# A change to a kernel

A Trainium2 kernel in raw Bass. Each change is traced through the code before it is run; then its result is given, and at the end why.

## The inputs

From the reference program:

~~~python
D_MODEL = 1024
BATCH = 1
SEQ = 256
DEPTH = 1
DEC_BATCH = 8
DEC_SEQ = 8
PAST_LEN = 2048
PAGE_SIZE = 128
MIX_WIDTH = D_MODEL
ATTN_WIDTH = MIX_WIDTH // 2
CONV_CH = MIX_WIDTH - ATTN_WIDTH
N_HEADS = 8
HEAD_DIM = ATTN_WIDTH // N_HEADS
MOBA_BLOCK = 256
MOBA_TOPK = 3
Q_CHUNK = 32
CONV_K = 31
GN_GROUPS = 8
D_FF = ((8 * D_MODEL // 3 + 255) // 256) * 256
DEEPNORM_ALPHA = (2.0 * DEPTH) ** 0.25
DEEPNORM_BETA = (8.0 * DEPTH) ** -0.25
LN_EPS = 1e-5
NEG_INF = -1e30
kernel_name = 'hymba_moba_conformer_macaron_decoder_step'
_drawn_inputs = setup_inputs
def setup_inputs(seed: int = 0) -> dict:
    key = jax.random.key(seed)
    ks = jax.random.split(key, 32)
    n_pages = PAST_LEN // PAGE_SIZE
    n_pool = (DEC_BATCH * n_pages * 5) // 4
    f32 = jnp.float32
    def nrm(k, shape, s):
        return jax.random.normal(k, shape, f32) * s
    w_in = nrm(ks[8], (DEPTH, D_MODEL, 3 * ATTN_WIDTH + 2 * CONV_CH), D_MODEL ** -0.5)
    w_in = w_in.at[:, :, 2 * ATTN_WIDTH:3 * ATTN_WIDTH].multiply(DEEPNORM_BETA)
    page_table = jax.random.permutation(ks[5], n_pool)[:DEC_BATCH * n_pages].reshape(DEC_BATCH, n_pages).astype(jnp.int32)
    return {
        'x_prompt': nrm(ks[0], (BATCH, SEQ, D_MODEL), 1.0),
        'x_sample': nrm(ks[1], (DEC_BATCH, DEC_SEQ, D_MODEL), 1.0),
        'cache_k': nrm(ks[2], (DEPTH, n_pool, N_HEADS, PAGE_SIZE, HEAD_DIM), 1.0),
        'cache_v': nrm(ks[3], (DEPTH, n_pool, N_HEADS, PAGE_SIZE, HEAD_DIM), 1.0),
        'state_conv': nrm(ks[4], (DEPTH, DEC_BATCH, CONV_K - 1, CONV_CH), 1.0),
        'page_table': page_table,
        'c_prompt': nrm(ks[6], (BATCH, D_MODEL), 1.0),
        'c_sample': nrm(ks[7], (DEC_BATCH, D_MODEL), 1.0),
        'w_ada': nrm(ks[9], (DEPTH, D_MODEL, 9 * D_MODEL), D_MODEL ** -0.5),
        'b_ada': nrm(ks[10], (DEPTH, 9 * D_MODEL), 0.02),
        'ffn1_wg': nrm(ks[11], (DEPTH, D_MODEL, D_FF), D_MODEL ** -0.5),
        'ffn1_wu': nrm(ks[12], (DEPTH, D_MODEL, D_FF), D_MODEL ** -0.5),
        'ffn1_wd': nrm(ks[13], (DEPTH, D_FF, D_MODEL), D_FF ** -0.5 * DEEPNORM_BETA),
        'w_in': w_in,
        'w_dw': nrm(ks[14], (DEPTH, CONV_K, CONV_CH), CONV_K ** -0.5),
        'b_dw': nrm(ks[15], (DEPTH, CONV_CH), 0.02),
        'gn_g': 1.0 + nrm(ks[16], (DEPTH, CONV_CH), 0.05),
        'gn_b': nrm(ks[17], (DEPTH, CONV_CH), 0.02),
        'beta_attn': 1.0 + nrm(ks[18], (DEPTH, ATTN_WIDTH), 0.05),
        'beta_conv': 1.0 + nrm(ks[19], (DEPTH, CONV_CH), 0.05),
        'w_out': nrm(ks[20], (DEPTH, MIX_WIDTH, D_MODEL), MIX_WIDTH ** -0.5 * DEEPNORM_BETA),
        'ffn2_wg': nrm(ks[21], (DEPTH, D_MODEL, D_FF), D_MODEL ** -0.5),
        'ffn2_wu': nrm(ks[22], (DEPTH, D_MODEL, D_FF), D_MODEL ** -0.5),
        'ffn2_wd': nrm(ks[23], (DEPTH, D_FF, D_MODEL), D_FF ** -0.5 * DEEPNORM_BETA),
        'ln_g': 1.0 + nrm(ks[24], (DEPTH, 3, D_MODEL), 0.05),
        'ln_b': nrm(ks[25], (DEPTH, 3, D_MODEL), 0.02),
    }
def setup_inputs(seed=0):
    import zlib
    import numpy as np
    out = dict(_drawn_inputs(seed))
    spreads = {}
    factors = {'b_dw': 8.0, 'gn_g': 7.606, 'gn_b': 22.089, 'beta_attn': 64.0, 'beta_conv': 8.0}
    for name, (base, spread) in spreads.items():
        noise = np.random.default_rng([zlib.crc32(name.encode()), seed]).standard_normal(out[name].shape)
        drawn = base * np.exp(spread * noise) if base else spread * noise
        out[name] = __import__('jax').numpy.asarray(drawn.astype(out[name].dtype))
    for name, factor in factors.items():
        out[name] = (out[name] * factor).astype(out[name].dtype)
    return out
~~~

## The kernel

This version passes the check below. Parts that the changes do not touch are left out, as marked.

~~~python
from contextlib import ExitStack
import numpy as np
import concourse.bass as bass
from concourse import mybir
F32 = mybir.dt.float32
F32R = mybir.dt.float32r
I32 = mybir.dt.int32
U32 = mybir.dt.uint32
ALU = mybir.AluOpType
ACT = mybir.ActivationFunctionType
AX = mybir.AxisListType.X
AXY = mybir.AxisListType.XY
P = 128
D = 1024
NCH = D // P
SEQ = 256
DB, DT = 8, 8
NS = DB * DT
T = SEQ + NS
# ... lines 20 to 22 left out
CC = 512
NCC = CC // P
TAPS = 31
ST = TAPS - 1
PAST, PAGE, BLK = 2048, 128, 256
# ... lines 28 to 38 left out
CB = ST + SEQ + DB * (ST + DT)
# ... lines 40 to 55 left out
def constants():
# ... lines 57 to 75 left out
    c[:, C_RC:C_RC + 8] = m[:, None] * (BLK * np.arange(8)[None, :] - PAST + (r - t)[:, None])
# ... lines 77 to 86 left out
    c[:, C_GOUT:C_GOUT + P] = p[:, None] % QG == col[None, :] // 64
    return c
UP1, DN1, WIN, WOUT, UP2, DN2 = (0, 8, 22), (22, 30, 12), (34, 42, 10), (44, 50, 4), (48, 54, 22), (70, 76, 12)
# ... lines 90 to 95 stand in the diff
ADA_ORDER = [0, 4, 1, 5, 2, 6, 3, 7]
DN_CHUNKS = (8, 8, 6)
DN_LEAD = ((4,), (5,), (6, 7), (8, 9), (10, 11), ())
# ... lines 99 to 160 left out
def build(nc, i, o):
    es = ExitStack()
    with es:
        def sb(name, shape, dt=F32, stack=es):
            return stack.enter_context(nc.sbuf_tensor(name, shape, dt))
        def sem(name):
            return es.enter_context(nc.semaphore(name))
        bank = es.enter_context(nc.psum_tensor("bank", [P, 8, 512], F32))
        con = sb("con", [P, C_N])
        xT = sb("xT", [P, NCH, T])
        yT = sb("yT", [P, NCH, T])
# ... lines 172 to 186 left out
        par2 = sb("par2", [P, 20])
        dwT = sb("dwT", [P, TAPS * NCC])
# ... lines 189 to 203 left out
        with ExitStack() as scope:
            uT = sb("uT", [P, 12, T], F32, scope)
            cbuf = sb("cbuf", [P, NCC, CB], F32, scope)
# ... lines 207 to 213 left out
            gsum = sb("gsum", [P, 2, 2, 8], F32, scope)
# ... lines 215 to 219 left out
            ebase = sb("ebase", [P, 2, 8], F32, scope)
# ... lines 221 to 230 left out
        s_two = (s_even[:, 0:PAST + 2 * NS].rearrange("p (b c) -> p b c", b=2), s_odd[:, :, :])
        sflat = s_odd[:, :, :].rearrange("p b c -> p (b c)")
        strow = pT[0:4 * ST, 0:2 * CC].rearrange("p (g c) -> p g c", g=2)
        ksam = sflat[0:NS, 768:768 + AW]
        cout = sflat[0:ST, 1280:1280 + CC]
# ... lines 236 to 241 left out
        gsam = rows[:, 0, :].rearrange("p (c k) -> p c k", c=NCC)
# ... lines 243 to 253 left out
        def bank_keys(half):
            return bank[:, 2 * half:2 * half + 2, :].rearrange("p b (x q n) -> p (b x) q n", x=2, q=2)
        ident = con[:, C_ID:C_ID + P]
# ... lines 257 to 262 stand in the diff
        w_hi, w_lo, w_used, ada_used = sem("w_hi"), sem("w_lo"), sem("w_used"), sem("ada_used")
        ada_in = [sem("ada_in0"), sem("ada_in1")]
        wo_in = [sem("wo_in0"), sem("wo_in1")]
        par_t, x_t, c_zero, c_silu, par_ready, x_in = (sem(n) for n in ("par_t", "x_t", "c_zero", "c_silu", "par_ready", "x_in"))
        ada_row, ada_t, ada_out = (sem(n) for n in ("ada_row", "ada_t", "ada_out"))
        m_ready, mh_ready, ml_ready, ax_ready, y_ready = (sem(n) for n in ("m_ready", "mh_ready", "ml_ready", "ax_ready", "y_ready"))
        shift_ready, xs_ready, mean_ready, yc_ready, sq_ready, sqsum_step, var_ready, std_ready, xn_ready, x_ready = (
            sem(n) for n in ("shift_ready", "xs_ready", "mean_ready", "yc_ready", "sq_ready", "sqsum_step", "var_ready", "std_ready",
                             "xn_ready", "x_ready"))
        rest_ready, dsq_ready, vd_ready, yd_ready, nr_ready, spread_mm, xd_ready = (
            sem(n) for n in ("rest_ready", "dsq_ready", "vd_ready", "yd_ready", "nr_ready", "spread_mm", "xd_ready"))
        g_ready = [sem("g_ready1"), sem("g_ready2")]
        silu_ready = [sem("silu_ready1"), sem("silu_ready2")]
        u_ready = [sem("u_ready1"), sem("u_ready2")]
        h_ready = [sem("h_ready1"), sem("h_ready2")]
        hh_ready = [sem("hh_ready1"), sem("hh_ready2")]
        hl_ready = [sem("hl_ready1"), sem("hl_ready2")]
        n_ready = sem("n_ready")
        dve_step, act_step, pool_step = sem("dve_step"), sem("act_step"), sem("pool_step")
        win_mm, sig_ready, glu_ready, u_out = (sem(n) for n in ("win_mm", "sig_ready", "glu_ready", "u_out"))
        tok_t, tok_out, st_t, st_in, gl_t, gl_out = (sem(n) for n in ("tok_t", "tok_out", "st_t", "st_in", "gl_t", "gl_out"))
        pad_ready, conv_ready = sem("pad_ready"), sem("conv_ready")
        ps_mm, ps_ready, pmax_ready, pexp, pp_ready, pp_t, pp_out, pv_mm, pv_out = (
            sem(n) for n in ("ps_mm", "ps_ready", "pmax_ready", "pexp", "pp_ready", "pp_t", "pp_out", "pv_mm", "pv_out"))
        q_zero, q_ready = sem("q_zero"), sem("q_ready")
        gs_copy, gsum_ready, gate_mm, nmax_ready, swap_mm, rsum_mm, ri_ready = (
            sem(n) for n in ("gs_copy", "gsum_ready", "gate_mm", "nmax_ready", "swap_mm", "rsum_mm", "ri_ready"))
        kt_ready, kt_low, kt_high, k_used, s_evac, own_ready, eb_ready, ex_ready, pt_ready, pt_evac, v_used, av_evac = (
            sem(n) for n in ("kt_ready", "kt_low", "kt_high", "k_used", "s_evac", "own_ready", "eb_ready", "ex_ready",
                             "pt_ready", "pt_evac", "v_used", "av_evac"))
        acc_ready, acc_evac, at_mm = sem("acc_ready"), sem("acc_evac"), sem("at_mm")
        conv_prompt, conv_sample = sem("conv_prompt"), sem("conv_sample")
        gm_mm, gc_ready, gq_ready, gv_mm, gs_ready, gx_ready, gy_ready = (
            sem(n) for n in ("gm_mm", "gc_ready", "gq_ready", "gv_mm", "gs_ready", "gx_ready", "gy_ready"))
        gr_ready, ge_mm = sem("gr_ready"), sem("ge_mm")
        ld_rows, centred = sem("ld_rows"), sem("centred")
        ysum_step = sem("ysum_step")
        mf_ready = sem("mf_ready")
        fold_step, fold_ready = sem("fold_step"), sem("fold_ready")
        out_t, out_row, stored = sem("out_t"), sem("out_row"), sem("stored")
        stored_early, stored_conv = sem("stored_early"), sem("stored_conv")
# ... lines 304 to 318 left out
        def page_numbers(b, engine=mybir.EngineType.SP):
# ... lines 320 to 333 left out
        def _(sp):
# ... lines 335 to 389 left out
            sp.dma_start(pages[:, :], i["page_table"].rearrange("b n -> (b n)").unsqueeze(0)).then_inc(ld_pages, 16)
            sp.dma_start(o["conv_sample_new"][0, :, 0:ST - DT, :], i["state_conv"][0, :, DT:ST, :]).then_inc(stored, 16)
# ... lines 392 to 398 left out
            def store_keys():
# ... lines 400 to 402 left out
                for b in range(DB):
                    sp.dma_start(o["k_sample_new"][0, b].rearrange("h t d -> t h d"),
                                 ksam[DT * b:DT * b + DT, :].rearrange("t (h d) -> t h d", h=NH)).then_inc(stored_early, 16)
            def store_conv():
                sp.wait_ge(gl_out, 2)
                for b in range(DB):
                    sp.dma_start(o["conv_sample_new"][0, b, ST - DT:ST, :], csam[DT * b:DT * b + DT, :]).then_inc(stored_conv, 16)
            def store_values():
                for pg in range(2):
                    sp.dma_start(o["v_prompt_new"][0, 0, pg].rearrange("h p d -> p h d"), vtok[:, pg, :].rearrange("p (h d) -> p h d", h=NH)).then_inc(stored, 16)
                for b in range(DB):
                    sp.dma_start(o["v_sample_new"][0, b].rearrange("h t d -> t h d"),
                                 vsam[DT * b:DT * b + DT, :].rearrange("t (h d) -> t h d", h=NH)).then_inc(stored, 16)
# ... lines 416 to 446 left out
            for dst, name in ((grow, "ln_g"), (brow, "ln_b")):
                sp.dma_start(dst, i[name][0, 2].unsqueeze(0).to_broadcast([P, D])).then_inc(ld_rows, 16)
            sp.wait_ge(w_lo, DN2[0] + 10)
            for dst, name in ((grow_s, "ln_g"), (brow_s, "ln_b")):
                for h in range(2):
                    sp.dma_start(dst[64 * h:64 * h + 64, :], i[name][0, 2, 512 * h:512 * h + 512].unsqueeze(0).to_broadcast([NS, D // 2])).then_inc(ld_rows, 16)
# ... lines 453 to 461 left out
            sp.wait_ge(stored, 16 * (1 + 6 + 2 + DB))
            sp.wait_ge(stored_conv, 16 * DB)
            sp.wait_ge(stored_early, 16 * N_EARLY)
        @block.gpsimd
        def _(pool):
            def y_sums(n):
                for q in range(1, 2 if n == 1 else 4):
# ... lines 469 to 471 left out
                    pool.tensor_tensor(tmp[:, 3, :], yT[:, 0, :] if q == 1 else tmp[:, 3, :], yT[:, q, :], ALU.add).then_inc(ysum_step, 1)
            def late_sum(n):
                pool.wait_ge(y_ready, 8 * n + 6)
                pool.wait_ge(shift_ready, n + 1)
                pool.tensor_tensor(tmp[:, 3, :], yT[:, 4, :], yT[:, 5, :], ALU.add).then_inc(ysum_step, 1)
            def square_sum(n, q):
# ... lines 478 to 480 left out
                pool.tensor_tensor(tmp[:, 2, :], tmp[:, 0, :] if q == 1 else tmp[:, 2, :], tmp[:, q % 2, :], ALU.add).then_inc(sqsum_step, 1)
# ... lines 482 to 487 left out
            def scale_x():
                pool.wait_ge(h_ready[0], 2)
                pool.tensor_scalar(xT[:, :, :], xT[:, :, :], ALPHA, None, ALU.mult).then_inc(ax_ready, 1)
# ... lines 491 to 493 left out
            for n, name in enumerate(("b_dw", "gn_g", "gn_b", "beta_attn", "beta_conv")):
                pool.dma_start(prow[4 * n:4 * n + 4, 1, :], i[name].rearrange("o (r f) -> (o r) f", f=P)).then_inc(ld_par, 16)
            pool.dma_start(prow[0:TAPS * NCC, 2, :], i["w_dw"].rearrange("o k (r f) -> (o k r) f", f=P)).then_inc(ld_par, 16)
            scale_x()
            pool.wait_ge(ada_out, FOLD)
            sc = adaT[:, :, :].rearrange("p (s k n) r -> p s k n r", s=3, k=3)[:, 1:3, 1]
            sh = adaT[:, :, :].rearrange("p (s k n) r -> p s k n r", s=3, k=3)[:, 1:3, 0]
            for n in range(2):
                pool.tensor_tensor(fold_g[:, n], sc[:, n], par1[:, 72 + 8 * n:80 + 8 * n].unsqueeze(2).to_broadcast([P, 8, 9]), ALU.mult)
                ins = pool.tensor_tensor(fold_b[:, n], sc[:, n], par1[:, 96 + 8 * n:104 + 8 * n].unsqueeze(2).to_broadcast([P, 8, 9]), ALU.mult)
            ins.then_inc(fold_step, 1)
            pool.wait_ge(fold_step, 1)
            for n in range(2):
                ins = pool.tensor_tensor(fold_b[:, n], fold_b[:, n], sh[:, n], ALU.add)
            ins.then_inc(fold_ready, 1)
            pool.tensor_scalar(par1[:, 72:88], par1[:, 72:88], ALPHA, None, ALU.mult)
            pool.tensor_scalar(par1[:, 96:112], par1[:, 96:112], ALPHA, None, ALU.mult).then_inc(fold_ready, 1)
            norm(0)
            pool.wait_ge(w_used, DN1[0] + DN1[2])
            pool.memset(cbuf[:, :, 0:ST], 0.0).then_inc(pad_ready, 1)
# ... lines 514 to 517 left out
            pool.wait_ge(x_ready, 8)
            steps = 0
            for c in range(1, NCC):
# ... lines 521 to 527 stand in the diff
                    pool.tensor_scalar(to[:, 0:SEQ], cbuf[:, c, k:k + SEQ], w, *more)
                    pool.tensor_scalar(to[:, SEQ:T].rearrange("p (b t) -> p b t", b=DB), sam[:, :, k:k + DT], w, *more).then_inc(pool_step, 1)
                    steps += 1
                    if k:
                        pool.wait_ge(pool_step, steps)
                        last = k == TAPS - 1
                        pool.tensor_tensor(acc_c, acc_c, to, ALU.add).then_inc(conv_ready if last else pool_step, 1)
                        steps += not last
# ... lines 536 to 539 left out
        def _(act):
# ... lines 541 to 568 left out
            def split_m(u):
                for n in mod_chunks(u):
                    act.wait_ge(m_ready, n + 1)
                    act.copy(mh[:, n, :], yT[:, n, :]).then_inc(mh_ready, 1)
# ... lines 573 to 616 left out
            def square(n, q):
# ... lines 618 to 623 left out
                act.activation(tmp[:, q % 2, :], yT[:, q, :], ACT.Square).then_inc(sq_ready, 1)
# ... lines 625 to 638 left out
            def next_x(n, q):
                at = 8 * n + q
                act.activation(xT[:, q, :], yT[:, q, :], ACT.Identity, scale=par1[:, 72 + at:73 + at], bias=par1[:, 96 + at:97 + at]).then_inc(x_ready, 1)
            def norm(n, first, meanwhile=lambda: None):
# ... lines 643 to 656 left out
                def rounded_samples(q0, q1):
                    act.wait_ge(m_ready, 8 + d + q1)
                    act.copy(mh[:, q0:q1, SEQ:T], uT[:, q0:q1, SEQ:T]).then_inc(mh_ready, q1 - q0)
# ... lines 660 to 678 left out
            def tokens_out(e):
                f = 256 * (e // 2)
                tok, sam = ((vtok, vsam), (ktok, ksam))[e % 2]
# ... lines 682 to 684 left out
                act.copy(sam[:, f:f + 256], bank[0:NS, 5, 0:256]).then_inc(tok_out, 1)
# ... lines 686 to 697 left out
            def glu_rows():
                act.wait_ge(gl_t, 1)
                act.copy(cout, bank[0:ST, 6, :]).then_inc(gl_out, 1)
# ... lines 701 to 713 left out
            def prompt_out(m):
                act.wait_ge(pv_mm, 2 * m + 2)
                act.copy(yT[:, m, 0:SEQ], bank[:, 5, 256:512]).then_inc(pv_out, 1)
            for u, b in enumerate(WIN_ORDER):
                for cc in range(2):
# ... lines 719 to 722 left out
                    if c >= 16:
                        act.wait_ge(x_ready, c - 15)
                        act.activation(yT[:, c - 16, :], src, ACT.Sigmoid).then_inc(sig_ready, 1)
# ... lines 726 to 740 left out
                    if slot == STATE_AT:
                        for g in range(2):
                            act.wait_ge(st_t, g + 1)
                            act.copy(cbuf[:, :, ST + SEQ + 4 * g * SB:ST + SEQ + 4 * (g + 1) * SB].rearrange("p c (b k) -> p c b k", b=4)[:, :, :, 0:ST],
                                     bank[:, 4 + g, 0:480].rearrange("p (c b k) -> p c b k", c=NCC, b=4)).then_inc(st_in, 1)
# ... lines 746 to 751 left out
            def last_heads(k):
# ... lines 753 to 758 left out
                if k == 2:
                    act.wait_ge(glu_ready, NCC)
                    act.copy(gsam.rearrange("p c (b t) -> p c b t", b=DB),
                             cbuf[:, :, ST + SEQ:CB].rearrange("p c (b k) -> p c b k", b=DB)[:, :, :, ST:SB]).then_inc(gs_copy, 1)
# ... lines 763 to 765 left out
            def keys_low(j, between={}):
# ... lines 767 to 771 left out
                for k in range(8):
# ... lines 773 to 784 left out
                        last_page(k - 1, numbers)
                    if k in between:
                        between[k]()
# ... lines 788 to 796 stand in the diff
                act.wait_ge(acc_ready, j + 1)
                act.wait_ge(ri_ready, j + 1)
                for b2 in range(2):
                    ins = act.mul(acc[:, b2, :], bank[:, 7, 256 * b2:256 * b2 + 256], ri[:, j % 2, b2:b2 + 1])
                ins.then_inc(acc_evac, 1)
            def probs_turned(j):
                for r in range(4):
                    act.wait_ge(pt_ready, 5 * j + r + 1)
                    act.copy(pT[:, 512 * r:512 * r + 512], bank[:, 4 + r % 2, :]).then_inc(pt_evac, 1)
                act.wait_ge(pt_ready, 5 * j + 5)
                act.copy(po[:, :], bank[0:NS, 6, 0:2 * P]).then_inc(pt_evac, 1)
            def attn_out(j):
                act.wait_ge(at_mm, j + 1)
                act.copy(yT[:, 0:NHP, SEQ + 2 * DT * j:SEQ + 2 * DT * (j + 1)].rearrange("p m (b t) -> p m b t", b=2),
                         bank[:, 7, 0:NS].rearrange("p (b m t) -> p m b t", b=2, m=NHP)).then_inc(av_evac, 1)
            def group_squares():
                act.wait_ge(stored_conv, 16 * DB)
                for c in range(NCC):
                    act.wait_ge(gc_ready, c + 1)
                    act.activation(tmp[:, c, :], yT[:, NCC + c, :], ACT.Square).then_inc(gq_ready, 1)
# ... lines 817 to 833 left out
            act.wait_ge(ge_mm, NCC)
            for c in range(NCC):
                act.wait_ge(gx_ready, c + 1)
                act.activation(tmp[:, c, :], yT[:, NCC + c, :], ACT.Silu, scale=par2[:, 4 + c:5 + c], bias=par2[:, 8 + c:9 + c]).then_inc(gy_ready, 1)
                act.wait_ge(gy_ready, c + 1)
                act.mul(mh[:, NCC + c, :], tmp[:, c, :], par2[:, 16 + c:17 + c]).then_inc(mh_ready, 1)
# ... lines 840 to 844 left out
            for c in range(NHP):
                act.mul(mh[:, c, :], yT[:, c, :], par2[:, 12 + c:13 + c]).then_inc(mh_ready, 1)
# ... lines 847 to 862 left out
        def _(dve):
# ... lines 864 to 878 left out
            dve.tensor_copy(dwT[:, :], bank[:, 1, 256:380]).then_inc(par_ready, 1)
# ... lines 880 to 882 left out
            def ada_turn(a, a_, b=6):
                dve.wait_ge(ada_t, a + 1)
                at = 2 * (ADA_ORDER[a] if isinstance(a, int) and a < len(ADA_ORDER) else a)
                dve.tensor_tensor(adaT[:, bass.ds(at, 2), :], bank[:, b + a_ % 2, 0:18].rearrange("p (c r) -> p c r", c=2),
                                  par1[:, bass.ds(at, 2)].unsqueeze(2).to_broadcast([P, 2, 9]), ALU.add).then_inc(ada_out, 1)
# ... lines 888 to 890 left out
            def samples(ap):
                return ap[:, SEQ:T].rearrange("p (b t) -> p b t", b=DB)
# ... lines 893 to 896 left out
            def modulate(sub, n):
                x, y = xT[:, n, :], yT[:, n, :]
                sc, sh = vec(sub, 1, n), vec(sub, 0, n)
                dve.tensor_scalar(y[:, 0:SEQ], x[:, 0:SEQ], sc[:, 0:1], sh[:, 0:1], ALU.mult, ALU.add)
                link(dve.tensor_tensor(samples(y), samples(x), per_seq(sc), ALU.mult))
                dve.tensor_tensor(samples(y), samples(y), per_seq(sh), ALU.add).then_inc(m_ready, 1)
# ... lines 903 to 905 left out
            def add_residual(sub, n, src, ready):
# ... lines 907 to 910 left out
                dve.tensor_tensor(samples(yT[:, n, :]), samples(yT[:, n, :]), samples(xT[:, n, :]), ALU.add).then_inc(y_ready, 1)
            def up(ffn, phase, down):
                sr, ur, hr, hhr, hlr = silu_ready[ffn], u_ready[ffn], h_ready[ffn], hh_ready[ffn], hl_ready[ffn]
                def body(pair, pair_):
# ... lines 915 to 924 left out
                    for cc in range(2):
# ... lines 926 to 929 left out
                        dve.tensor_tensor(tmp[:, 2 + cc, :], bank[:, 2 + cc, 0:T], tmp[:, cc, :], ALU.mult).then_inc(hr, 1)
# ... lines 931 to 939 left out
            def shift(n):
                sums = bank[:, NORM_BANKS[n][0]:NORM_BANKS[n][0] + 1, 0:T].to_broadcast([P, 2, T])
                dve.wait_ge(shift_ready, n + 1)
                for q in (0, 1):
                    y = yT[:, 2 * q:2 * q + 2, :]
                    dve.scalar_tensor_tensor(y, sums, -2.0, y, ALU.mult, ALU.add).then_inc(yc_ready, 1)
                for q in (2, 3):
                    x = xT[:, 2 * q:2 * q + 2, :]
                    dve.scalar_tensor_tensor(x, sums, -2.0, x, ALU.mult, ALU.add).then_inc(xs_ready, 1)
                dve.wait_ge(xs_ready, 2 * n + 2)
            def down(sub, phase, nxt, n0):
                dve.wait_ge(*((ax_ready, 1) if sub == 0 else (x_ready, 16)))
                for u in range(phase[2]):
                    nb, third = down_unit(u)
                    last = u == phase[2] - 1
# ... lines 955 to 962 left out
                    if third == 2:
                        for cc in range(2):
# ... lines 965 to 969 left out
                            if nxt is None and last and cc == 0:
                                dve.wait_ge(ysum_step, 4 * sub + 4)
                                dve.wait_ge(y_ready, 8 * sub + 7)
                                dve.tensor_tensor(tmp[:, 3, :], tmp[:, 3, :], yT[:, 6, :], ALU.add).then_inc(ysum_step, 1)
                                dve.wait_ge(sqsum_step, 5 * sub + 5)
                                dve.wait_ge(sq_ready, 8 * sub + 7)
                                dve.tensor_tensor(tmp[:, 2, :], tmp[:, 2, :], tmp[:, 0, :], ALU.add).then_inc(sqsum_step, 1)
            def norm(n, after=lambda: None):
# ... lines 978 to 992 left out
                def scale(q0, q1):
                    y = yT[:, q0:q1, :].rearrange("p c (g t) -> p c g t", g=2)
                    dve.wait_ge(yd_ready, 4 * n + q0 // 2 + 1)
                    dve.tensor_tensor(y, y, scales.unsqueeze(1).to_broadcast([P, q1 - q0, 2, NSPREAD]), ALU.mult).then_inc(xn_ready, q1 - q0)
                def samples_of(q0, q1):
# ... lines 998 to 1004 left out
                    dve.tensor_tensor(sample_part(uT), sample_part(uT), rows_of(fold_b), ALU.add).then_inc(m_ready, n_q)
# ... lines 1006 to 1034 left out
            dve.wait_ge(ada_out, 12)
            half_gate(0)
            down(0, DN1, WIN, 0)
# ... lines 1038 to 1057 stand in the diff
                    dve.wait_ge(pp_t, h - 2)
                sc = ps_[:, h % 3, :]
                dve.scalar_tensor_tensor(sc, con[:, C_REL:C_REL + 384], 2.0 ** -(h + 1), bank[:, 6, 0:384], ALU.mult, ALU.add).then_inc(ps_ready, 1)
                dve.wait_ge(ps_ready, h + 1)
                dve.tensor_reduce(pm[:, h % 3, 0:1], sc[:, 0:P], AX, ALU.max, negate=True)
                dve.tensor_reduce(pm[:, h % 3, 1:2], sc[:, P:3 * P], AX, ALU.max, negate=True).then_inc(pmax_ready, 1)
            def prompt_probs(h):
                dve.wait_ge(pexp, h + 1)
                link(dve.reciprocal(pr[:, h % 3, :], pz[:, h % 3, :]))
                dve.tensor_scalar(ps_[:, h % 3, 0:P], ps_[:, h % 3, 0:P], pr[:, h % 3, 0:1], None, ALU.mult)
                dve.tensor_scalar(ps_[:, h % 3, P:3 * P], ps_[:, h % 3, P:3 * P], pr[:, h % 3, 1:2], None, ALU.mult).then_inc(pp_ready, 1)
            for u, b in enumerate(WIN_ORDER):
                for cc in range(2):
# ... lines 1071 to 1075 left out
                    if win_kind(u) == 1:
# ... lines 1077 to 1080 left out
                        dve.tensor_tensor(cbuf[:, c, ST:ST + SEQ], src[:, 0:SEQ], yT[:, c, 0:SEQ], ALU.mult)
                        dve.tensor_tensor(cbuf[:, c, ST + SEQ:CB].rearrange("p (b k) -> p b k", b=DB)[:, :, ST:SB],
                                          samples(src), samples(yT[:, c, :]), ALU.mult).then_inc(glu_ready, 1)
                    if slot in (6, 8):
# ... lines 1085 to 1091 stand in the diff
                        prompt_scores(head_scored(slot))
            def score_chunk(j, g):
                b2, n = g // 2, 4 * (g % 2)
                dve.wait_ge(k_used, 8 * j + 2 * g + 2)
                if j == 1 and g == 0:
                    dve.wait_ge(stored_early, 16 * N_EARLY)
# ... lines 1098 to 1104 stand in the diff
            def keys_high(j, between={}):
                for k in range(8):
                    n = 8 * j + k
                    if n not in ACT_HIGH:
                        dve.wait_ge(kt_ready, 2 * n + 2)
                        if n >= 2:
                            dve.wait_ge(k_used, n - 1)
                        if n - 1 in ACT_HIGH:
                            dve.wait_ge(kt_high, n)
                        dve.tensor_copy(kT_view(k, 1), bank_keys(1)).then_inc(kt_high, 1)
                    if k in between:
                        between[k]()
                    if k % 2 == 0 and k:
                        score_chunk(j, k // 2 - 1)
            def own_added(j):
                s = s_two[j % 2]
                dve.wait_ge(own_ready, j + 1)
# ... lines 1122 to 1134 stand in the diff
                dve.tensor_reduce(top[:, 1:2, 8:9], s[:, 1:2, PAST // 2:], AX, ALU.max)
                for b2 in range(2):
                    ins = dve.max_index(gidx[:, b2, :], gmax[:, b2, :], gate[:, b2, :])
                link(ins)
                link(dve.tensor_copy(gidf[:, :, :], gidx[:, :, :]))
                for b2 in range(2):
                    ins = dve.tensor_tensor(hit[:, b2], con[:, C_IOTA:C_IOTA + 8].unsqueeze(2).to_broadcast([P, 8, 3]),
                                            gidf[:, b2, 0:3].unsqueeze(1).to_broadcast([P, 8, 3]), ALU.is_equal)
                link(ins)
                link(dve.tensor_reduce(ebase[:, :, :], hit[:, :, :, :], AX, ALU.add))
                link(dve.tensor_scalar(ebase[:, :, :], ebase[:, :, :], -1.0, -NEG, ALU.add, ALU.mult))
                link(dve.tensor_tensor(ebase[:, :, :], ebase[:, :, :], con[:, C_RC:C_RC + 8].unsqueeze(1).to_broadcast([P, 2, 8]), ALU.add))
                link(dve.tensor_tensor(top[:, :, 0:8], top[:, :, 0:8], ebase[:, :, :], ALU.add))
                dve.tensor_reduce(nmax[:, :], top, AX, ALU.max, negate=True).then_inc(nmax_ready, 1)
# ... lines 1149 to 1155 stand in the diff
            def sums_ready(j):
# ... lines 1157 to 1187 stand in the diff
                dve.wait_ge(ge_mm, c + 1)
                y = yT[:, NCC + c, :]
                dve.tensor_tensor(y, y, bank[:, c, 0:T], ALU.mult).then_inc(gx_ready, 1)
            def low_mix(n, src, at):
                c = MIX_ORDER[n]
                dve.wait_ge(mh_ready, 16 + n + 1)
                dve.scalar_tensor_tensor(ml[:, c, :], src, par2[:, at:at + 1], mh[:, c, :].bitcast(F32), ALU.mult, ALU.subtract).then_inc(ml_ready, 1)
            lo(WOUT, 0)
            for c in range(NCC):
                low_mix(c, tmp[:, c, :], 16 + c)
            lo(WOUT, 1)
            for c in range(NHP):
                low_mix(NCC + c, yT[:, c, :], 12 + c)
            dve.wait_ge(x_ready, 8)
            lo(WOUT, 2)
            for u in range(WOUT[2]):
# ... lines 1204 to 1206 left out
                for cc in range(2):
# ... lines 1208 to 1211 left out
                    if n == 3:
                        for q in (2, 3):
                            dve.wait_ge(ysum_step, 4 + q - 1)
                            dve.wait_ge(y_ready, 8 + q + 1)
                            dve.tensor_tensor(tmp[:, 3, :], tmp[:, 3, :], yT[:, q, :], ALU.add).then_inc(ysum_step, 1)
# ... lines 1217 to 1221 left out
            def centre_rows(n):
# ... lines 1223 to 1227 left out
                dve.scalar_tensor_tensor(yrow[:, tt, c], bank[:, OUT_BANKS[n], :], t_mean[:, tt:tt + 1], grow[:, c] if tt < 2 else grow_s,
                                         ALU.subtract, ALU.mult).then_inc(centred, 1)
            def scale_rows(n):
# ... lines 1231 to 1233 left out
                dve.scalar_tensor_tensor(yrow[:, tt, c], yrow[:, tt, c], t_inv[:, tt:tt + 1], brow[:, c] if tt < 2 else brow_s,
                                         ALU.mult, ALU.add).then_inc(out_row, 1)
# ... lines 1236 to 1248 left out
        def _(pe):
# ... lines 1250 to 1252 left out
            def turn_params():
# ... lines 1254 to 1256 left out
                pe.transpose(bank[:, 1, 256:380], prow[0:TAPS * NCC, 2, :], ident[0:124, 0:124]).then_inc(par_t, 1)
# ... lines 1258 to 1311 left out
            def products(targets, parts, ready, start=True, stop=True):
                for n, (kk, h_, l_) in enumerate(parts):
                    ready(n)
                    for b, slot, cc, done in targets:
                        c = slice(UC * kk + P * cc, UC * kk + P * cc + P)
                        last = stop and n == len(parts) - 1
# ... lines 1318 to 1422 left out
            def norm(n):
# ... lines 1424 to 1438 left out
                spread(rest, yT[:, 7, :], 2).then_inc(rest_ready, 1)
# ... lines 1440 to 1480 left out
            def turn_glu():
                pe.wait_ge(glu_ready, NCC)
# ... lines 1483 to 1547 left out
            def scores(j, k):
# ... lines 1549 to 1555 left out
                if k % 2 == 0:
# ... lines 1557 to 1560 left out
                    elif j:
                        pe.wait_ge(pt_evac, 5 * j)
# ... lines 1563 to 1565 left out
                        h = 2 * g4 + e
                        out = bank[QG * g4:QG * g4 + QG, 4 + g % 2, :].rearrange("p (i c n x) -> p i c x n", i=2, c=2, x=4)[:, :, k % 2]
                        ins = pe.matmul(out, qb[:, 2 * j + k // 4, h, :], keys[:, :, :, h, :], start=e == 0, stop=e == 1)
# ... lines 1569 to 1574 stand in the diff
                                        uT[:, NHP + g4, SEQ:T], start=True, stop=True)
                ins.then_inc(own_ready, 1)
            def pair_keys(j, between={}):
                for k in range(8):
                    raw_wait(keys_at(j, k))
                    turn_keys(j, k, 0)
# ... lines 1581 to 1587 stand in the diff
                scores(j, 7)
            def parities(ready, count, matrix, at, src, n, done):
                pe.wait_ge(ready, count)
                pe.matmul(bank[:, 6, at:at + n], con[:, matrix:matrix + P], src, start=True, stop=True).then_inc(done, 1)
            def gate_sum(j):
                parities(gsum_ready, j + 1, C_SUM, 256, gsum[:, j % 2].rearrange("p b n -> p (b n)"), 16, gate_mm)
# ... lines 1594 to 1599 stand in the diff
                pe.wait_ge(ex_ready, j + 1)
                if j == 0:
                    pe.wait_ge(s_evac, 8)
                for r in range(4):
                    if r >= 2:
                        pe.wait_ge(pt_evac, 5 * j + r - 1)
                    for x in range(4):
                        at = 512 * (r % 2) + 256 * (x % 2) + 128 * (x // 2)
# ... lines 1608 to 1613 stand in the diff
            def pair_values(j, between):
                if j:
                    pe.wait_ge(av_evac, j)
                for k in range(8):
# ... lines 1618 to 1623 stand in the diff
                        for g4 in range(NHP):
                            ins = pe.matmul(bank[QG * g4:QG * g4 + QG, 7, 256 * b2:256 * b2 + 256].rearrange("p (e f) -> p e f", e=2),
                                            pT[:, at + QG * g4:at + QG * g4 + QG], values[:, 2 * g4:2 * g4 + 2, P * i_:P * i_ + P],
                                            start=(c == 0 and i_ == 0), stop=False)
                    ins.then_inc(v_used, 1)
# ... lines 1629 to 1634 stand in the diff
                                            vsam[:, P * g4:P * g4 + P].rearrange("k (e d) -> k e d", e=2), start=False, stop=True)
                ins.then_inc(acc_ready, 1)
            def attn_turn(j):
                pe.wait_ge(acc_evac, j + 1)
                for b2 in range(2):
                    for e in range(2):
                        for r in range(2):
                            at = C_TURN + QG * (2 * e + r)
                            ins = pe.matmul(bank[64 * e:64 * e + 64, 7, QG * b2:QG * b2 + QG], acc[:, b2, HD * (2 * e + r):HD * (2 * e + r) + HD],
                                            con[:, at:at + QG], start=r == 0, stop=r == 1)
                ins.then_inc(at_mm, 1)
            for u in (8, 9):
# ... lines 1647 to 1663 stand in the diff
                pair_probs(j)
                attn_turn(j - 1)
            def group_means():
                pe.wait_ge(conv_prompt, TAPS)
                pe.wait_ge(conv_sample, TAPS)
                pe.wait_ge(conv_ready, NCC - 1)
                for c in range(NCC):
                    pe.matmul(bank[:, c, 0:T], gnones, yT[:, NCC + c, :], start=True, stop=True).then_inc(gm_mm, 1)
            def group_variances():
                for c in range(NCC):
# ... lines 1674 to 1676 left out
            def group_scales():
                pe.wait_ge(gr_ready, 1)
                for c in range(NCC):
                    pe.matmul(bank[:, c, 0:T], con[QG * c:QG * c + QG, C_GOUT:C_GOUT + P], tmp[QG * c:QG * c + QG, 1, :],
# ... lines 1681 to 1687 stand in the diff
                products(first[2 * u:2 * u + 2], m_parts(MIX_ORDER[c0:c1]), lambda n: pe.wait_ge(ml_ready, 16 + c0 + n + 1),
                         start=c0 == 0, stop=False)
            pair_values(3, {2: group_scales, 5: lambda: conv_half(0, 0, NCC), 6: lambda: conv_half(1, 0, 2)})
            conv_half(1, 2, 3)
            attn_turn(3)
            conv_half(1, 3, NCC)
            for u in range(2):
                products(first[2 * u:2 * u + 2], m_parts(MIX_ORDER[NCC:]), lambda n: pe.wait_ge(ml_ready, 16 + NCC + n + 1), start=False)
# ... lines 1696 to 1706 left out
            def token_sums(b, src, part):
                for tt in range(4):
                    to = bank[:, b + tt, 0:1] if tt < 2 else bank[64 * (tt - 2):64 * (tt - 2) + 64, b + 2, 0:1]
                    ins = pe.matmul(to, src[:, P * tt:P * tt + P] if tt < 2 else src[:, SEQ:T], lnones[:, 0:1], start=part == 0, stop=part == 1)
                return ins
            def turn_out(n):
                tt, half = OUT_GROUPS[n]
                for c in range(4):
                    if tt < 2:
                        ins = pe.transpose(bank[:, OUT_BANKS[n], P * c:P * c + P], yT[:, 4 * half + c, P * tt:P * tt + P], ident)
# ... lines 1717 to 1725 left out
            token_sums(0, yT[:, 7, :], 1).then_inc(rest_ready, 1)
# ... lines 1727 to 1743 left out
    arrays, ins, outs = {}, {}, {}
# ... lines 1745 to 1747 left out
        ins[name] = nc.dram_tensor(f"in_{name}", a.shape, mybir.dt.from_np(a.dtype), kind="ExternalInput").ap()
# ... lines 1749 to 1753 left out
~~~

## The check

Each version is built for the chip and then run in the instruction-level simulator with its race detector on. The run must end, and the outputs must be finite and agree with the reference within bounds. A version can fail by a data race, a semaphore race, a deadlock, NaN or inf, wrong values, a read of memory that it has not written, or a refusal by the build. The simulator fills memory that was never written with NaN and refuses most reads of bytes that still belong to an earlier tile.

## Change 1, to the kernel above

~~~diff
--- before.py
+++ after.py
@@ -90,6 +90,7 @@
 ADA0 = 8
 KVN, KV_RING = 64, 8
 ACT_HIGH = (8 + 2, 8 + 5)
+THIRD = 6
 ADAN = 9 * D // UC
 ADA_DN = ADAN - 6
 FOLD = 32
@@ -257,6 +258,7 @@
         lnones = con[:, C_LN:C_LN + P]
         gnones = con[:, C_GN:C_GN + P]
         ld_c, c_t, ld_ident = sem("ld_c"), sem("c_t"), sem("ld_ident")
+        own_moved, gate_moved, third_prompt, third_sample = sem("own_moved"), sem("gate_moved"), sem("third_prompt"), sem("third_sample")
         ld_con, ld_par, ld_x, ld_pages, ld_state = sem("ld_con"), sem("ld_par"), sem("ld_x"), sem("ld_pages"), sem("ld_state")
         raw_in = [sem(f"raw_in{k}") for k in range(RING)]
         kv_in = [sem(f"kv_in{k}") for k in range(KV_RING)]
@@ -521,7 +523,10 @@
                 pool.wait_ge(glu_ready, c + 1)
                 acc_c = yT[:, NCC + c, :]
                 sam = cbuf[:, c, ST + SEQ:CB].rearrange("p (b k) -> p b k", b=DB)
-                for k in range(TAPS):
+                if c == 3:
+                    pool.wait_ge(third_prompt, THIRD)
+                    pool.wait_ge(third_sample, THIRD)
+                for k in range(THIRD if c == 3 else 0, TAPS):
                     w = dwT[:, NCC * k + c:NCC * k + c + 1]
                     to = acc_c if k == 0 else tmp[:, k % 2, :]
                     more = (par2[:, c:c + 1], ALU.mult, ALU.add) if k == 0 else (None, ALU.mult)
@@ -788,9 +793,9 @@
                 if j:
                     last_page(7, numbers)
             def probs(j):
-                act.wait_ge(eb_ready, j + 1)
                 s = s_two[j % 2]
                 for b2 in range(2):
+                    act.wait_ge(eb_ready, 2 * j + b2 + 1)
                     ins = act.activation(s[:, b2, :], s[:, b2, :], ACT.Exp, bias=ebias[:, b2:b2 + 1], accum_out=rt[:, b2:b2 + 1])
                 ins.then_inc(ex_ready, 1)
             def acc_out(j):
@@ -1038,20 +1043,22 @@
             norm(0, lambda: lo(WIN, 2))
             dve.wait_ge(ada_out, ADAN)
             half_gate(2)
-            def conv_taps(first, last):
-                sum_c = yT[:, NCC, :]
+            def conv_taps(c, first, last, on_prompt, on_sample):
+                sum_c = yT[:, NCC + c, :]
                 for k in range(first, last):
-                    sam = cbuf[:, 0, ST + SEQ:CB].rearrange("p (b k) -> p b k", b=DB)[:, :, k:k + DT]
-                    w = dwT[:, NCC * k:NCC * k + 1]
+                    sam = cbuf[:, c, ST + SEQ:CB].rearrange("p (b k) -> p b k", b=DB)[:, :, k:k + DT]
+                    w = dwT[:, NCC * k + c:NCC * k + c + 1]
                     if k == 0:
                         dve.wait_ge(x_ready, 8)
-                        dve.tensor_scalar(sum_c[:, 0:SEQ], cbuf[:, 0, k:k + SEQ], w, par2[:, 0:1], ALU.mult, ALU.add).then_inc(conv_prompt, 1)
-                        dve.tensor_scalar(samples(sum_c), sam, w, par2[:, 0:1], ALU.mult, ALU.add).then_inc(conv_sample, 1)
+                        dve.tensor_scalar(sum_c[:, 0:SEQ], cbuf[:, c, k:k + SEQ], w, par2[:, c:c + 1], ALU.mult, ALU.add).then_inc(on_prompt, 1)
+                        dve.tensor_scalar(samples(sum_c), sam, w, par2[:, c:c + 1], ALU.mult, ALU.add).then_inc(on_sample, 1)
                     else:
-                        dve.wait_ge(conv_prompt, k)
-                        dve.scalar_tensor_tensor(sum_c[:, 0:SEQ], cbuf[:, 0, k:k + SEQ], w, sum_c[:, 0:SEQ], ALU.mult, ALU.add).then_inc(conv_prompt, 1)
-                        dve.wait_ge(conv_sample, k)
-                        dve.scalar_tensor_tensor(samples(sum_c), sam, w, samples(sum_c), ALU.mult, ALU.add).then_inc(conv_sample, 1)
+                        dve.wait_ge(on_prompt, k)
+                        dve.scalar_tensor_tensor(sum_c[:, 0:SEQ], cbuf[:, c, k:k + SEQ], w, sum_c[:, 0:SEQ], ALU.mult, ALU.add).then_inc(on_prompt, 1)
+                        dve.wait_ge(on_sample, k)
+                        dve.scalar_tensor_tensor(samples(sum_c), sam, w, samples(sum_c), ALU.mult, ALU.add).then_inc(on_sample, 1)
+            def first_taps(first, last):
+                conv_taps(0, first, last, conv_prompt, conv_sample)
             def prompt_scores(h):
                 dve.wait_ge(ps_mm, h + 1)
                 if h >= 3:
@@ -1085,7 +1092,7 @@
                         dve.wait_ge(glu_ready, 2)
                         dve.wait_ge(st_in, 2)
                         dve.wait_ge(pad_ready, 1)
-                        conv_taps(3 * slot - 18, 3 * slot - 12)
+                        first_taps(3 * slot - 18, 3 * slot - 12)
                     if head_scored(slot - 1) is not None:
                         prompt_probs(head_scored(slot - 1))
                     if head_scored(slot) is not None:
@@ -1098,7 +1105,9 @@
                 if j >= 2 and g == 0:
                     dve.wait_ge(pt_ready, 5 * (j - 1))
                 sbk, sc = bank[:, 4 + g % 2, :], s_two[j % 2][:, b2, P * n:P * n + 512]
-                dve.tensor_reduce(gsum[:, j % 2, b2, n:n + 4], sbk.rearrange("p (m x) -> p x m", x=4), AX, ALU.add)
+                ins = dve.tensor_reduce(gsum[:, j % 2, b2, n:n + 4], sbk.rearrange("p (m x) -> p x m", x=4), AX, ALU.add)
+                if g == 3:
+                    ins.then_inc(gsum_ready, 1)
                 dve.scalar_tensor_tensor(sc, con[:, C_POS:C_POS + 512], con[:, C_M:C_M + 1], sbk, ALU.mult, ALU.add).then_inc(s_evac, 1)
                 dve.wait_ge(s_evac, 4 * j + g + 1)
                 dve.tensor_reduce(bmax[:, j % 2, b2, n:n + 4], sc.rearrange("p (m x) -> p x m", x=4), AX, ALU.max)
@@ -1122,13 +1131,13 @@
                 for b2 in range(2):
                     ins = dve.tensor_tensor(s[:, b2, PAST // 2:], bank[:, 6, NS * b2:NS * b2 + NS],
                                             con[:, C_OWN + 56 - DT * (2 * j + b2):C_OWN + 56 - DT * (2 * j + b2) + NS], ALU.add)
-                ins.then_inc(gsum_ready, 1)
+                ins.then_inc(own_moved, 1)
             def blocks_chosen(j):
                 s, top = s_two[j % 2], bmax[:, j % 2]
-                dve.wait_ge(gsum_ready, j + 1)
+                dve.wait_ge(own_moved, j + 1)
                 dve.wait_ge(gate_mm, j + 1)
                 link(dve.tensor_copy(gate[:, :, :], bank[:, 6, 256:272].rearrange("p (b n) -> p b n", b=2)))
-                dve.tensor_reduce(top[:, 0:1, 8:9], s[:, 0:1, PAST // 2:], AX, ALU.max)
+                dve.tensor_reduce(top[:, 0:1, 8:9], s[:, 0:1, PAST // 2:], AX, ALU.max).then_inc(gate_moved, 1)
                 for b2 in range(2):
                     ins = dve.max(gmax[:, b2, :], gate[:, b2, :])
                 link(ins)
@@ -1149,7 +1158,8 @@
             def blocks_added(j, b2):
                 for g in range(2):
                     sc = s_two[j % 2][:, b2, 512 * g:512 * g + 512].rearrange("p (m x) -> p m x", x=4)
-                    dve.tensor_tensor(sc, sc, ebase[:, b2, 4 * g:4 * g + 4].unsqueeze(1).to_broadcast([P, P, 4]), ALU.add)
+                    ins = dve.tensor_tensor(sc, sc, ebase[:, b2, 4 * g:4 * g + 4].unsqueeze(1).to_broadcast([P, P, 4]), ALU.add)
+                return ins
             def bias_ready(j):
                 dve.wait_ge(swap_mm, j + 1)
                 dve.tensor_tensor(ebias[:, :], nmax[:, :], bank[:, 6, 288:290], ALU.min).then_inc(eb_ready, 1)
@@ -1157,31 +1167,38 @@
                 dve.wait_ge(rsum_mm, j + 1)
                 dve.reciprocal(ri[:, j % 2, :], bank[:, 6, 320:322]).then_inc(ri_ready, 1)
             def first_pair():
+                own_added(0)
                 score_chunk(0, 3)
-                own_added(0)
             def first_bias():
-                blocks_added(0, 1)
                 bias_ready(0)
+                blocks_added(0, 1).then_inc(eb_ready, 1)
             keys_high(0, {0: lambda: prompt_probs(7)})
-            keys_high(1, {0: first_pair, 1: lambda: blocks_chosen(0), 3: lambda: blocks_added(0, 0), 4: first_bias, 7: lambda: sums_ready(0)})
-            taps = (12, 12, 25, TAPS)
+            keys_high(1, {0: first_pair, 1: lambda: blocks_chosen(0), 3: lambda: blocks_added(0, 0), 4: first_bias, 6: lambda: own_added(1), 7: lambda: sums_ready(0)})
             for j in range(1, 4):
                 if j > 1:
-                    keys_high(j)
+                    between = {6: lambda: own_added(j)}
+                    if j == 2:
+                        for n, k in enumerate((1, 3, 5, 7)):
+                            between[k] = lambda n=n: first_taps(17 + n, 18 + n)
+                    keys_high(j, between)
                 score_chunk(j, 3)
-                own_added(j)
                 blocks_chosen(j)
-                for b2 in range(2):
-                    blocks_added(j, b2)
+                blocks_added(j, 0)
                 bias_ready(j)
-                if j == 3:
+                blocks_added(j, 1).then_inc(eb_ready, 1)
+                if j < 3:
+                    first_taps(*((12, 17), (21, 25))[j - 1])
+                else:
                     for c in range(NCC):
                         dve.wait_ge(gm_mm, c + 1)
                         y = yT[:, NCC + c, :]
                         dve.tensor_tensor(y, y, bank[:, c, 0:T], ALU.subtract).then_inc(gc_ready, 1)
                 sums_ready(j)
-                if j < 3:
-                    conv_taps(taps[j], taps[j + 1])
+                if j == 1:
+                    dve.wait_ge(glu_ready, NCC)
+                    conv_taps(3, 0, THIRD, third_prompt, third_sample)
+                if j == 2:
+                    first_taps(25, TAPS)
             dve.wait_ge(gs_ready, 1)
             dve.reciprocal(tmp[:, 1, :], tmp[:, 0, :]).then_inc(gr_ready, 1)
             for c in range(NCC):
@@ -1569,6 +1586,8 @@
                 ins.then_inc(k_used, 1)
             def own_scores(j):
                 pe.wait_ge(gl_out, 2)
+                if j == 1:
+                    pe.wait_ge(eb_ready, 1)
                 for b2 in range(2):
                     for g4 in range(NHP):
                         ins = pe.matmul(bank[QG * g4:QG * g4 + QG, 6, NS * b2:NS * b2 + NS], qo[:, 2 * j + b2, g4, :],
@@ -1581,7 +1600,7 @@
                     turn_keys(j, k, 1)
                     if k:
                         scores(j, k - 1)
-                    if k == 4 and j != 1:
+                    if k == (5 if j == 1 else 4):
                         own_scores(j)
                     if k in between:
                         between[k]()
@@ -1594,6 +1613,8 @@
             def max_swap(j):
                 parities(nmax_ready, j + 1, C_SWAP, 288, nmax[:, :], 2, swap_mm)
             def prob_sum(j):
+                if j == 0:
+                    pe.wait_ge(own_moved, 2)
                 parities(ex_ready, j + 1, C_SUM, 320, rt[:, :], 2, rsum_mm)
             def pair_probs(j):
                 s = s_two[j % 2]
@@ -1608,6 +1629,8 @@
                         ins = pe.transpose(bank[:, 4 + r % 2, P * x:P * x + P], s[:, r // 2, at:at + P], ident)
                     ins.then_inc(pt_ready, 1)
                 pe.wait_ge(ri_ready, j + 1)
+                if j == 0:
+                    pe.wait_ge(gate_moved, 2)
                 for b2 in range(2):
                     ins = pe.transpose(bank[0:NS, 6, P * b2:P * b2 + P], s[:, b2, PAST // 2:], ident)
                 ins.then_inc(pt_ready, 1)
@@ -1618,6 +1641,8 @@
                     c, b2 = k % 4, k // 4
                     kvi = values_at(j, k)
                     raw_wait(kvi)
+                    if k % 2 == 0:
+                        pe.wait_ge(pt_evac, 5 * j + k // 2 + 1)
                     values = kv_raw(kvi).rearrange("p (h f) -> p h f", h=NH)
                     for i_ in range(2):
                         at = P * (8 * b2 + 2 * c + i_)
@@ -1629,6 +1654,7 @@
                     if k in between:
                         between[k]()
                     if c == 3:
+                        pe.wait_ge(pt_evac, 5 * j + 5)
                         for g4 in range(NHP):
                             diagonal = bank[QG * g4:QG * g4 + QG, 7, 256 * b2:256 * b2 + 256].rearrange("p (a d) -> p a d", a=4)[:, 0:4:3, :]
                             ins = pe.matmul(diagonal, po[:, P * b2 + QG * g4:P * b2 + QG * g4 + QG],
@@ -1647,17 +1673,17 @@
                 for cc in range(2):
                     pe.wait_ge(*evacuated(u, cc))
             pair_keys(0, {0: lambda: prompt_steps(20), 1: lambda: prompt_steps(21), 2: lambda: prompt_steps(22), 3: turn_glu})
-            pair_keys(1, {1: lambda: gate_sum(0), 3: lambda: max_swap(0), 6: lambda: prob_sum(0)})
+            pair_keys(1, {1: lambda: gate_sum(0), 3: lambda: max_swap(0), 7: lambda: prob_sum(0)})
+            gate_sum(1)
             pair_probs(0)
-            pe.wait_ge(pt_evac, 5)
-            own_scores(1)
             def next_pair(j):
                 if j > 1:
                     pair_keys(j)
-                    pe.wait_ge(pt_evac, 5 * j)
-                steps = {0: lambda: gate_sum(j), 2: lambda: max_swap(j), 5: lambda: prob_sum(j)}
+                steps = {4: lambda: max_swap(j), 7: lambda: prob_sum(j)}
+                if j > 1:
+                    steps[0] = lambda: gate_sum(j)
                 if j == 3:
-                    steps[3] = group_means
+                    steps[6] = group_means
                 pair_values(j - 1, steps)
                 if j == 3:
                     group_variances()
@@ -1681,7 +1707,6 @@
                               start=True, stop=True).then_inc(ge_mm, 1)
             for j in range(1, 4):
                 next_pair(j)
-            pe.wait_ge(pt_evac, 20)
             first = [(2 * u + cc, slot_w(WOUT, u), cc, (n_ready, w_used)[cc]) for u in range(2) for cc in range(2)]
             def conv_half(u, c0, c1):
                 pe.wait_ge(w_lo, WOUT[0] + u + 1)
~~~

### Trace

1. Hunks in order.
- `THIRD = 6`; new semaphores own_moved, gate_moved, third_prompt, third_sample.
- Pool: channel group 3 waits for both third semaphores at 6, and its taps run 6..30.
- ACT `probs`: eb_ready is waited per b2, at 2j+b2+1.
- DVE: `conv_taps` takes c and two semaphores; `first_taps` wraps c = 0.
- `score_chunk`: gsum_ready moves to the g = 3 reduce. `own_added` increments own_moved; `blocks_chosen` increments gate_moved.
- `blocks_added` returns its last instruction; own_added, bias and taps are reordered.
- PE: own_scores(1) moves to k = 5 of pair_keys(1); new waits in own_scores, prob_sum, pair_probs and pair_values. gate_sum(1) precedes pair_probs(0). The waits pt_evac 5j and 20 go.

2. Taps of group 0. Slots 6 and 8 give `first_taps(0,6)` and `(6,12)`. Then come j=1: 12..16; keys_high(2) at k = 1,3,5,7: 17,18,19,20; j=2: 21..24, then 25..30. Every tap occurs once, in rising order. Tap k waits for on_prompt ≥ k after k increments, so both counters reach 31, which `group_means` awaits. `lambda n=n` binds n; `own_added(j)` is called in its own iteration.

3. Taps of group 3. DVE waits glu_ready NCC; st_in and pad_ready were awaited at slot 6. k = 0 writes yT[:, 7, :] with par2[:, 3:4]; k = 5 brings both counters to 6. Weight column 4k+3 matches Pool's `NCC * k + c`. Pool waits for 6 on both, so its first add to acc_c at k = 6 follows DVE's last write. conv_ready is still incremented at k = 30, so `NCC - 1` holds.

4. Pool's step count when k starts at 6. The product increments pool_step and steps; `if k:` is true, so it waits, adds and counts again. The count agrees.
Does tmp[:, 0, :] collide? The last add for c = 2 (k = 30) reads tmp[:, 0, :], and c = 3, k = 6 writes tmp[:, 0, :] (6 % 2 = 0). Formerly k = 0 wrote acc_c, then k = 1 used the other half. The third waits come from DVE and say nothing of Pool's add; what separates this read from the write is `pool.wait_ge(conv_ready, c)` at the end of the c = 2 pass. The Trainium skill's GPSIMD Engine Reference says a core starts instruction N+1 only after its share of N, and warns only about partitions of different cores. Both instructions use the same partitions, so each core reads before it overwrites. This is a write after a read within one core, and Pool's wait on `conv_ready` orders it.

5. eb_ready. For each j, bias_ready gives 2j+1 and the last instruction of blocks_added(j, 1) gives 2j+2. ACT reads s[:, 0] at 2j+1: blocks_added(j, 0) precedes bias_ready on DVE's strict FIFO in both first_pair's schedule (k = 3, then k = 4) and the later loop. s[:, 1] waits for 2j+2. ACT's exp on b2 = 0 and DVE's add on b2 = 1 are disjoint. Are ebias and rt overwritten early? bias_ready(j+1) lies behind `sums_ready(j)`, which waits on rsum_mm, itself after ex_ready j+1. Ordered.

6. gsum_ready at g = 3. Chunks 0 to 2 wrote their gsum columns earlier on the same queue, and own_added(j) now always precedes score_chunk(j, 3): first_pair for j = 0, k = 6 otherwise. So when gate_sum writes bank 6 columns 256..271, DVE's read of columns 0..127 is past.

7. Bank 6 through j = 1.
- own_scores(1) at k = 5 waits for eb_ready 1: DVE has read gate (256..271) and swap (288..289) for j = 0.
- DVE next touches bank 6 in own_added(1), after own_ready 2.
- prob_sum(0) at k = 7 waits own_moved 2, so that read is over. sums_ready(0) then reads 320..321 after rsum_mm.
- gate_sum(1) waits gsum_ready 2, issued on DVE after sums_ready(0).
- The po transposes wait ri_ready 1 and `gate_moved, 2`; gate_moved sits on the reduce behind the linked gate copy. Own scores were moved earlier.
- max_swap(1) is at k = 4 of pair_values(0), after k = 3 waited pt_evac 5, so ACT's po copy is done.
No two engines meet in bank 6.

8. Does that order close a cycle? PE k = 5 needs bias_ready(0), in DVE's k = 4. That needs swap_mm 1 (PE k = 3), nmax (DVE k = 1) and gate_mm (PE k = 1). DVE k = 4 needs kt_ready 26 from PE k = 4 and k_used 11 from PE k = 3. DVE k = 6 needs kt_ready 30, produced at PE k = 6 after own_scores(1); the kT copy precedes own_added(1), so PE's scores(1, 6) at k = 7 is fed. prob_sum(0) needs own_moved 2 and ex_ready 1, both from earlier work. score_chunk(1, 3) needs k_used 16, from scores(1, 7) after PE's loop, before gate_sum(1) waits. blocks_chosen(1) needs gate_mm 2, issued before pair_probs(0) waits gate_moved 2. No cycle on the printed lines; ACT's order of keys and probs is partly left out.

9. j = 2 and 3. own_scores(2) at k = 4 follows pair_probs(1), which waited ri_ready 2, so sums_ready(1) has read. The po copy of j = 1 is covered where `scores` has `pe.wait_ge(pt_evac, 5 * j)`; its branch condition is left out. gate_sum(2) at k = 0 follows own_scores(2) and own_moved through gsum_ready 3. max_swap(2) at 4 awaits nmax; prob_sum(2) at 7 follows ex_ready 3. The same holds for j = 3.

10. pair_values and the removed waits. At k = 0 it waits 5j+1, at k = 2 5j+2, at k = 4 5j+3, at k = 6 5j+4. Columns for k = 0,1 are 0..511, for k = 2,3 512..1023, for k = 4,5 1024..1535, for k = 6,7 1536..2047: exactly the quarter r = k // 2 copied by ACT. po is awaited at 5j+5 (k = 3). For j = 3 that is 16..20, replacing the removed 20. ACT's overwrite of pT needs the next pt_ready, which PE issues after the values.

11. s reuse. own_added(1) writes s_odd after score_chunk(1, 0) waited stored_early; own_added(2) and (3) come after g = 0 waited pt_ready 5 and 10, which include the po transposes. Other aliases on s_odd are left out.

12. group_means at step 6. DVE at j = 3 awaits gm_mm only after bias_ready(3), fed by step 4. sums_ready(3) needs step 7, after gm_mm. conv_prompt 31 comes from j = 2, so nothing circles.

13. Weighing. No certain fault appears. The riskiest new access is Pool's overwrite of tmp[:, 0, :] at c = 3, k = 6, closed by Pool's wait on `conv_ready`; next is own_scores(1) into bank 6, closed by `pe.wait_ge(eb_ready, 1)`. The forecast is a pass, with a race as the residual risk.

Verdict before the run: it passes the check (chance of passing: 82 in 100).

### Result

The version passed the check. It also gave the right result on a Trainium2 chip.

## Why change 1 passed

A near version failed with a data race:

~~~text
PsumBankConflict: PSUM bank conflict (core 0): DVE READ(bank) and the earlier PE WRITE(bank) both use PSUM bank 6, partitions 0-31, and nothing orders them: the earlier instruction is PE instruction #2850 and engine DVE is only synchronized with PE instructions through #2825.
Prior Instruction I-8405 :  PE Matmult wait:S[gsum_ready]>=1 out=[dt.float32@bank_set+3328:[[4096, 128], [1, 16]]] in=[dt.float32@gsum_set:[[32, 128], [1, 16]], dt.float32@con_set+1434:[[1979, 128], [1, 128]]] start_tensor_calc=True stop_tensor_calc=True tile_size=(128, 128) tile_position=(0, 0)  update:S[gate_mm]++1
[cut]
~~~

From that version to this one (the hunks that bear on the fault; 7 others are left out):

~~~diff
--- before.py
+++ after.py
@@ -1168,6 +1168,6 @@
                 dve.reciprocal(ri[:, j % 2, :], bank[:, 6, 320:322]).then_inc(ri_ready, 1)
             def first_pair():
+                own_added(0)
                 score_chunk(0, 3)
-                own_added(0)
             def first_bias():
                 bias_ready(0)
~~~

The easiest place to break was bank 6 at the first pair. `gsum_ready` now fires on the g = 3 reduce in `score_chunk`, and `gate_sum(0)` waits only for that before writing columns 256..271. DVE still has to read columns 0..127 of the same bank in `own_added(0)`.

This version calls `own_added(0)` before `score_chunk(0, 3)`, so on DVE's in-order queue the read precedes the increment. For later pairs `own_added(j)` runs at k = 6, also ahead of chunk 3.

The near version had the two calls the other way round. Its message names the PE write: `wait:S[gsum_ready]>=1` at offset 3328 = 6·512 + 256, updating `gate_mm`, which is `gate_sum(0)`. The DVE read is not named; in the printed order `own_added(0)` is the only DVE read of bank 6 between that increment and DVE's wait on `gate_mm`. The original kernel had that order too, but there `own_added` itself incremented `gsum_ready` after its reads.

The deciding rule is that two engines may not use one PSUM bank and quadrant unordered, even at different columns. The message reports it, and the PSUM page agrees. The other bank 6 waits that change 1 adds guard other pairs of accesses.

The trace in hindsight. Step 6 decided it: it places `own_added(j)` before `score_chunk(j, 3)` for every pair, exactly the order that the near version lacked for j = 0. Step 7 closes the rest of bank 6 through j = 1.

Step 13 ranked Pool's `tmp[:, 0, :]` overwrite first, but the near run broke at bank 6. Steps 8, 9 and 11 leaned on left-out code: ACT's order, a branch in `scores`, and aliases on `s_odd`. The pass settles those doubts for the simulator. The correct chip result shows no harm in that run.

To carry over. When a semaphore increment moves to an earlier instruction, list every access that the old position covered, and check that each still precedes the new increment on its queue or is covered by another wait; in PSUM compare bank and quadrant, not columns.
